# A change to a kernel

A Trainium2 kernel in Tile. Each change is traced through the code before it is run; then its result is given, and at the end why.

## The inputs

From the reference program:

~~~python
D_MODEL = 1024
BATCH = 1
SEQ = 512
DEPTH = 1
CHUNK = 64
RWKV_HEAD_DIM = 64
RWKV_WIDTH = D_MODEL
RWKV_HEADS = RWKV_WIDTH // RWKV_HEAD_DIM
CONV_WIDTH = D_MODEL
CONV_KERNEL = 31
DECAY_LORA = D_MODEL // 16
A_LORA = D_MODEL // 16
V_LORA = D_MODEL // 32
G_LORA = D_MODEL // 8
D_FF = -(-8 * D_MODEL // (3 * 256)) * 256
N_IN_COLS = 3 * RWKV_WIDTH + 2 * CONV_WIDTH + 2 * D_MODEL
RMS_EPS = 1e-6
LN_EPS = 1e-5
GN_EPS = 64e-5
kernel_name = 'rwkv7_conformer_gated_hybrid'
_drawn_inputs = setup_inputs
def setup_inputs(seed: int = 0) -> dict:
    key = jax.random.key(seed)
    ks = iter(jax.random.split(key, 48))
    def nrm(shape, scale):
        return jax.random.normal(next(ks), shape, jnp.float32) * scale
    def unif(shape, lo, hi):
        return jax.random.uniform(next(ks), shape, jnp.float32, lo, hi)
    L, D, RW, CW = DEPTH, D_MODEL, RWKV_WIDTH, CONV_WIDTH
    Lv = DEPTH - 1
    return {
        'x': nrm((BATCH, SEQ, D), 1.0),
        'pre_mix_norm': 1.0 + nrm((L, D), 0.05),
        'post_mix_norm': 1.0 + nrm((L, D), 0.05),
        'pre_ffn_norm': 1.0 + nrm((L, D), 0.05),
        'post_ffn_norm': 1.0 + nrm((L, D), 0.05),
        'w_in': nrm((L, D, N_IN_COLS), D ** -0.5),
        'mu_rkv': unif((L, 3, RW), 0.0, 1.0),
        'mu_wag': unif((L, 3, D), 0.0, 1.0),
        'decay_w0': unif((L, RW), -6.0, -1.0),
        'decay_w1': nrm((L, D, DECAY_LORA), D ** -0.5),
        'decay_w2': nrm((L, DECAY_LORA, RW), 0.5 * DECAY_LORA ** -0.5),
        'a_0': nrm((L, RW), 0.5),
        'a_1': nrm((L, D, A_LORA), D ** -0.5),
        'a_2': nrm((L, A_LORA, RW), 0.5 * A_LORA ** -0.5),
        'g_1': nrm((L, D, G_LORA), D ** -0.5),
        'g_2': nrm((L, G_LORA, RW), G_LORA ** -0.5),
        'vres_mu': unif((Lv, D), 0.0, 1.0),
        'vres_0': nrm((Lv, RW), 0.5),
        'vres_1': nrm((Lv, D, V_LORA), D ** -0.5),
        'vres_2': nrm((Lv, V_LORA, RW), 0.5 * V_LORA ** -0.5),
        'k_k': 0.85 + nrm((L, RW), 0.05),
        'k_a': 1.0 + nrm((L, RW), 0.05),
        'r_k': nrm((L, RWKV_HEADS, RWKV_HEAD_DIM), 0.1),
        'gn_w': 1.0 + nrm((L, RW), 0.05),
        'gn_b': nrm((L, RW), 0.01),
        'w_rwkv_out': nrm((L, RW, D), RW ** -0.5),
        'conv_dw': nrm((L, CONV_KERNEL, CW), CONV_KERNEL ** -0.5),
        'conv_b': nrm((L, CW), 0.01),
        'conv_ln_w': 1.0 + nrm((L, CW), 0.05),
        'conv_ln_b': nrm((L, CW), 0.01),
        'w_conv_out': nrm((L, CW, D), CW ** -0.5),
        'w_out': nrm((L, D, D), D ** -0.5),
        'ffn_w_gate': nrm((L, D, D_FF), D ** -0.5),
        'ffn_w_up': nrm((L, D, D_FF), D ** -0.5),
        'ffn_w_down': nrm((L, D_FF, D), D_FF ** -0.5),
    }
def setup_inputs(seed=0):
    import zlib
    import numpy as np
    out = dict(_drawn_inputs(seed))
    spreads = {}
    factors = {'decay_w1': 4.447, 'decay_w2': 4.448, 'gn_b': 8.0, 'conv_b': 4.913, 'conv_ln_b': 8.0}
    for name, (base, spread) in spreads.items():
        noise = np.random.default_rng([zlib.crc32(name.encode()), seed]).standard_normal(out[name].shape)
        drawn = base * np.exp(spread * noise) if base else spread * noise
        out[name] = __import__('jax').numpy.asarray(drawn.astype(out[name].dtype))
    for name, factor in factors.items():
        out[name] = (out[name] * factor).astype(out[name].dtype)
    return out
~~~

## The kernel

This version passes the check below.

~~~python
import math
from contextlib import ExitStack
import concourse.bass as bass
import concourse.tile as tile
from concourse import mybir
from concourse._compat import with_exitstack
F32 = mybir.dt.float32
F32R = mybir.dt.float32r
AF = mybir.ActivationFunctionType
ALU = mybir.AluOpType
AX = mybir.AxisListType
PSUM = bass.MemoryType.PSUM
P = 128
T = 512
D = 1024
NT = D // P
L = 64
NCH = T // L
HD = 64
B32 = 32
FF = 2816
NF = FF // P
KW = 31
WK = 4
PERIOD = 44.0
NCL = 3
CPERIOD = 96.0
CPERIOD2 = 24.0
CONV0 = 90.0
DTC = 0.6
PIN = False
POST = 30.0
LEAD = 14.0
DTF = 0.7
SOLVE = 24.0
CH0 = 0.0
CHP = 6.2
CHS = 1.4
C0 = math.exp(-0.5)
RMS_EPS = 1e-6
LN_EPS = 1e-5
GN_EPS = 64e-5
VECS = ["pre_mix_norm", "post_mix_norm", "pre_ffn_norm", "post_ffn_norm",
        "mu_r", "mu_k", "mu_v", "mu_w", "mu_a", "mu_g",
        "decay_w0", "a_0", "k_k", "k_a", "r_k", "gn_w", "gn_b",
        "conv_b", "conv_ln_w", "conv_ln_b"]
NV = len(VECS)
C_ID, C_CEN, C_BO = 0, 128, 256
C_STR, C_INC = 384, 448
C_SEL, C_SELV, C_ONE = 512, 514, 516
C_EYE, C_RST = 520, 776
NC = 776 + T
def _constants():
    import numpy as np
    c = np.zeros((P, NC), np.float32)
    p = np.arange(P)
    same = (p[:, None] // HD == p[None, :] // HD).astype(np.float32)
    c[:, C_ID:C_ID + P] = np.eye(P)
    c[:, C_CEN:C_CEN + P] = np.eye(P) - same / HD
    c[:, C_BO:C_BO + P] = same
    t = np.arange(L)
    c[:, C_STR:C_STR + L] = (p[:, None] % L) < t[None]
    c[:, C_INC:C_INC + L] = (p[:, None] % L) <= t[None]
    c[:, C_SEL:C_SEL + 2] = p[:, None] // HD == np.arange(2)[None]
    c[:, C_SELV:C_SELV + 2] = c[:, C_SEL:C_SEL + 2] / HD
    c[:, C_ONE] = 1.0 / D
    cls = (p // 8) % 4
    i, q = np.meshgrid(np.arange(B32), np.arange(8), indexing="ij")
    c[:, C_EYE:C_EYE + 256] = (i.reshape(1, -1) == 4 * q.reshape(1, -1) + cls[:, None])
    c[:, C_RST:C_RST + T] = (np.arange(T) % L != 0)[None]
    return c
@with_exitstack
def tile_hybrid_block(ctx, tc, xT, cst, prm, dwp, wl1, w2g, w_in, w_ro, w_co, w_o,
                      w_gt, w_up, w_dn, outT, dbg=None):
    nc = tc.nc
    V, G, S = nc.vector, nc.gpsimd, nc.scalar
    pinned = [False]
    class PE:
        @staticmethod
        def matmul(*a, **k):
            i = nc.tensor.matmul(*a, **k)
            return tc.keep_in_program_order(i) if pinned[0] else i
        @staticmethod
        def transpose(*a, **k):
            i = nc.tensor.transpose(*a, **k)
            return tc.keep_in_program_order(i) if pinned[0] else i
    def order(later, earlier):
        tc.add_manual_dep(later.ins, earlier.ins.name,
                          mybir.DependencyInfo(mybir.DependencyClass.NoSync,
                                               mybir.DependencyReason.DATA),
                          reason="psum accumulation order")
    cp = ctx.enter_context(tc.tile_pool(name="cp", bufs=1))
    wp = ctx.enter_context(tc.tile_pool(name="wp", bufs=3))
    tp = ctx.enter_context(tc.tile_pool(name="tp", bufs=1))
    sp = ctx.enter_context(tc.tile_pool(name="sp", bufs=2))
    pd = ctx.enter_context(tc.tile_pool(name="pd", bufs=2, space=PSUM))
    pm = ctx.enter_context(tc.tile_pool(name="pm", bufs=2, space=PSUM))
    pc = ctx.enter_context(tc.tile_pool(name="pc", bufs=1, space=PSUM))
    py = ctx.enter_context(tc.tile_pool(name="py", bufs=1, space=PSUM))
    def tmp(name, tag=None, bufs=1, cols=T):
        return tp.tile([P, cols], F32, tag=tag or name, bufs=bufs, name=name)
    def f(ap):
        return ap.bitcast(F32)
    cs = cp.tile([P, NC], F32, name="cs")
    pr = cp.tile([P, NV * NT], F32, name="pr")
    dw = cp.tile([P, NT * KW], F32, name="dw")
    drv = cp.tile([P, 7 * NT], F32, name="drv")
    ident = cs[:, C_ID:C_ID + P]
    cen = cs[:, C_CEN:C_CEN + P]
    bones = cs[:, C_BO:C_BO + P]
    m_str = cs[:, C_STR:C_STR + L]
    m_inc = cs[:, C_INC:C_INC + L]
    sel2 = cs[:, C_SEL:C_SEL + 2]
    sel2v = cs[:, C_SELV:C_SELV + 2]
    ones = cs[:, C_ONE:C_ONE + 1]
    eyeP = cs[:, C_EYE:C_EYE + 256]
    reset = cs[:, C_RST:C_RST + T]
    def vec(name, ct, lo=0, hi=P):
        j = VECS.index(name) * NT + ct
        return pr[lo:hi, j:j + 1]
    def vecs(name, n=1):
        j = VECS.index(name) * NT
        return pr[:, j:j + n * NT]
    D_OMR, D_OMK, D_OMV, D_W0H, D_A0H, D_KAH, D_KAO = range(7)
    def der(d, ct):
        return drv[:, d * NT + ct:d * NT + ct + 1]
    def split(src, hi, lo, eng=None):
        S.activation(out=hi, in_=src, func=AF.Copy)
        (eng or V).tensor_sub(lo, src, f(hi))
    def wload(wap, nk, eng=None):
        wf = wp.tile([P, nk * P], F32, tag="wf", name="wf")
        wh = wp.tile([P, nk * P], F32R, tag="wh", name="wh")
        wl = wp.tile([P, nk * P], F32R, tag="wl", name="wl")
        nc.sync.dma_start(out=wf, in_=wap)
        split(wf, wh, wl, eng)
        return wh, wl
    def acc3(ps, wh, wl, ks, rh, rl, first, last):
        n = len(ks)
        for j, k in enumerate(ks):
            a, b = wh[:, j * P:(j + 1) * P], wl[:, j * P:(j + 1) * P]
            PE.matmul(ps, lhsT=a, rhs=rh(k), start=first and j == 0, stop=False)
            PE.matmul(ps, lhsT=a, rhs=rl(k), start=False, stop=False)
            PE.matmul(ps, lhsT=b, rhs=rh(k), start=False, stop=last and j == n - 1)
    def dense(wap, rh, rl, eng=None, name="dn"):
        ps = pd.tile([P, T], F32, tag="dn", name=name)
        nk = wap.shape[1] // P
        for k0 in range(0, nk, WK):
            n = min(WK, nk - k0)
            wh, wl = wload(wap[:, k0 * P:(k0 + n) * P], n, eng)
            acc3(ps, wh, wl, range(k0, k0 + n), rh, rl, k0 == 0, k0 + n == nk)
        return ps
    def colstat(dst, src, rhs):
        for b in range(4):
            PE.matmul(dst(b), lhsT=src[:, b * P:(b + 1) * P], rhs=rhs, start=True, stop=True)
    def bcast(ps, lhs):
        for b in range(4):
            PE.matmul(ps[:, b * P:(b + 1) * P], lhsT=lhs(b), rhs=ident, start=True, stop=True)
    def bcast2(ps, r8, rx):
        S.activation(out=rx.rearrange("p (a v) -> p a v", v=HD),
                     in_=r8.unsqueeze(2).to_broadcast([P, 8, HD]), func=AF.Copy)
        bcast(ps, lambda b: rx[:, b * P:(b + 1) * P])
    def rstd_from(red, eps, n):
        a = sp.tile([P, n], F32, tag="st", bufs=6, name="ve")
        V.tensor_scalar_add(a, red, eps)
        b = sp.tile([P, n], F32, tag="st", bufs=6, name="sd")
        S.activation(out=b, in_=a, func=AF.Sqrt)
        r = sp.tile([P, n], F32, tag="st", bufs=6, name="rs")
        V.reciprocal(r, b)
        return r
    def all_rstd(ps_all, eps):
        red = sp.tile([P, 4], F32, tag="st", bufs=6, name="red")
        V.tensor_reduce(out=red, in_=ps_all, axis=AX.X, op=ALU.add)
        r = rstd_from(red, eps, 4)
        bc = pm.tile([P, T], F32, tag="sm", name="bc")
        bcast(bc, lambda b: r[:, b:b + 1].to_broadcast([P, P]))
        return bc
    ctx_h = ExitStack()
    hp = ctx_h.enter_context(tc.tile_pool(name="hp", bufs=1))
    HH = hp.tile([P, NT, T + 2], F32R, name="HH")
    HL = hp.tile([P, NT, T + 2], F32R, name="HL")
    hh = lambda k: HH[:, k, 2:T + 2]
    hl = lambda k: HL[:, k, 2:T + 2]
    hhs = lambda k: HH[:, k, 1:T + 1]
    hls = lambda k: HL[:, k, 1:T + 1]
    LH = hp.tile([P, T], F32R, name="LH")
    LL = hp.tile([P, T], F32R, name="LL")
    GH = hp.tile([P, T], F32R, name="GH")
    GL = hp.tile([P, T], F32R, name="GL")
    ctx_e = ExitStack()
    ep_ = ctx_e.enter_context(tc.tile_pool(name="early", bufs=1))
    xs = ep_.tile([P, NT, T], F32, name="xs")
    wa = ep_.tile([P, NT, 256], F32, name="wa")
    wb = ep_.tile([P, NT, 256], F32, name="wb")
    AH = ep_.tile([P, NT, 256], F32R, name="AH")
    AL = ep_.tile([P, NT, 256], F32R, name="AL")
    BH = ep_.tile([P, NT, 256], F32R, name="BH")
    BL = ep_.tile([P, NT, 256], F32R, name="BL")
    for k in range(NT):
        nc.sync.dma_start(out=xs[:, k, :], in_=xT[k * P:(k + 1) * P, :])
    nc.scalar.dma_start(out=cs, in_=cst)
    nc.scalar.dma_start(out=pr, in_=prm)
    nc.scalar.dma_start(out=wa, in_=wl1)
    nc.scalar.dma_start(out=dw, in_=dwp)
    for t_ in (HH, HL):
        G.memset(f(t_[:, :, 0:2]), 0.0)
    psx = pm.tile([P, 4, NT], F32, tag="sm", name="psx")
    for k in range(NT):
        sq = tmp("sq", bufs=2)
        S.activation(out=sq, in_=xs[:, k, :], func=AF.Square)
        colstat(lambda b: psx[:, b, k:k + 1], sq, ones)
    bcx = all_rstd(psx, RMS_EPS)
    for k in range(NT):
        V.scalar_tensor_tensor(out=xs[:, k, :], in0=xs[:, k, :], scalar=vec("pre_mix_norm", k),
                               in1=bcx, op0=ALU.mult, op1=ALU.mult)
        split(xs[:, k, :], hh(k), hl(k))
    V.tensor_scalar(out=drv[:, 0:3 * NT], in0=vecs("mu_r", 3), scalar1=-1.0, scalar2=1.0,
                    op0=ALU.mult, op1=ALU.add)
    V.tensor_scalar_mul(drv[:, 3 * NT:5 * NT], vecs("decay_w0", 2), 0.5)
    V.tensor_scalar_mul(drv[:, 5 * NT:6 * NT], vecs("k_a"), 0.5)
    V.tensor_scalar(out=drv[:, 6 * NT:7 * NT], in0=vecs("k_a"), scalar1=-0.5, scalar2=1.0,
                    op0=ALU.mult, op1=ALU.add)
    V.tensor_scalar_mul(dw, dw, 0.5)
    for (lo, hi, nm) in ((0, 64, "mu_w"), (64, 128, "mu_a"), (128, 256, "mu_g")):
        mu = vecs(nm).unsqueeze(2).to_broadcast([P, NT, hi - lo])
        V.tensor_mul(wb[:, :, lo:hi], wa[:, :, lo:hi], mu)
    V.tensor_sub(wa, wa, wb)
    split(wa, AH, AL)
    split(wb, BH, BL)
    for (lo, XH, XL) in ((0, LH, LL), (128, GH, GL)):
        ps = pd.tile([P, T], F32, tag="dn", name="lora")
        seq = []
        for k in range(NT):
            for (wh, wl, rh, rl) in ((AH, AL, hh, hl), (BH, BL, hhs, hls)):
                a, b = wh[:, k, lo:lo + P], wl[:, k, lo:lo + P]
                seq += [(a, rh(k)), (a, rl(k)), (b, rh(k))]
        for j, (w_, x_) in enumerate(seq):
            PE.matmul(ps, lhsT=w_, rhs=x_, start=j == 0, stop=j == len(seq) - 1)
        lo_f = tmp("lo_f", "ys")
        if lo == 0:
            S.activation(out=lo_f[0:64], in_=ps[0:64], func=AF.Tanh)
            S.activation(out=lo_f[64:128], in_=ps[64:128], func=AF.Copy)
        else:
            S.activation(out=lo_f, in_=ps, func=AF.Tanh, scale=0.5)
            S.activation(out=lo_f, in_=lo_f, func=AF.Identity, scale=0.5, bias=0.5)
        split(lo_f, XH, XL)
    ctx_e.close()
    ya = hp.tile([P, NT, T], F32, tag="ya", name="ya")
    ca = hp.tile([P, NT, T], F32, tag="ca", name="ca")
    cpad = []
    for j in range(2):
        t_ = hp.tile([P, KW - 1 + T], F32, tag=f"cpad{j}", bufs=1, name=f"cpad{j}")
        G.memset(t_[:, 0:KW - 1], 0.0)
        cpad.append(t_)
    ctx_w = ExitStack()
    kp = ctx_w.enter_context(tc.tile_pool(name="kp", bufs=2))
    Pbd = []
    for j in range(2):
        t_ = kp.tile([P, NCH, P], F32, tag=f"Pbd{j}", bufs=1, name=f"Pbd{j}")
        G.memset(t_, 0.0)
        Pbd.append(t_)
    Sbd = []
    for j in range(2):
        t_ = kp.tile([P, P], F32, tag=f"Sbd{j}", bufs=1, name=f"Sbd{j}")
        G.memset(t_, 0.0)
        Sbd.append(t_)
    def ktmp(name, bufs=1, cols=T):
        return kp.tile([P, cols], F32, tag=name, bufs=bufs, name=name)
    def lerp(ps, dmu, nm, ct):
        t_ = ktmp(nm, bufs=1 if nm == "mu_k" else 2)
        S.activation(out=t_, in_=ps, func=AF.Identity, scale=der(dmu, ct))
        V.scalar_tensor_tensor(out=t_[:, 1:T], in0=ps[:, 0:T - 1], scalar=vec(nm, ct),
                               in1=t_[:, 1:T], op0=ALU.mult, op1=ALU.add)
        return t_
    def ch3(ap):
        return ap.rearrange("p (c t) -> p c t", c=NCH)
    def low3(ps, h_, l_, lo, hi, cols, XH, XL):
        a, b = h_[lo:hi, cols], l_[lo:hi, cols]
        PE.matmul(ps, lhsT=a, rhs=XH[lo:hi], start=True, stop=False)
        PE.matmul(ps, lhsT=a, rhs=XL[lo:hi], start=False, stop=False)
        PE.matmul(ps, lhsT=b, rhs=XH[lo:hi], start=False, stop=True)
    E, O = slice(0, 64), slice(64, 128)
    st = [{} for _ in range(NT)]
    plan = []
    def at(ct, t):
        def add(fn):
            plan.append((ct * PERIOD + t, len(plan), fn))
            return fn
        return add
    solved = [None]
    def plan_dense(t0, dt, wap, then):
        d = {}
        def load(k0):
            d[k0] = wload(wap[:, k0 * P:(k0 + WK) * P], WK)
        def mm(k):
            if k == 0:
                d["ps"] = pd.tile([P, T], F32, tag="dn", name="dn")
            k0 = k // WK * WK
            wh, wl = d[k0]
            j = k - k0
            cols = slice(j * P, (j + 1) * P)
            acc3(d["ps"], wh[:, cols], wl[:, cols], [k], hh, hl, k == 0, k == NT - 1)
        for k0 in range(0, NT, WK):
            at(0, t0 + 3 * dt * k0 - LEAD)(lambda k0=k0: load(k0))
        for k in range(NT):
            at(0, t0 + 3 * dt * k)(lambda k=k: mm(k))
        at(0, t0 + 3 * dt * NT)(lambda: then(d["ps"]))
    DT = PERIOD / 72 * DTF
    DL = 24 * DT
    CHT = max(2 * DL + 14.0 + SOLVE, 3 * DL + 4.0) + CH0
    def plan_decay(ct):
        s_ = st[ct]
        @at(ct, 0.0)
        def _():
            w2f = wp.tile([P, 256], F32, tag="w2f", bufs=1, name="w2f")
            w2h = wp.tile([P, 256], F32R, tag="w2h", bufs=3, name="w2h")
            w2l = wp.tile([P, 256], F32R, tag="w2l", bufs=3, name="w2l")
            nc.sync.dma_start(out=w2f, in_=w2g[ct])
            split(w2f, w2h, w2l)
            s_["g2"] = (w2h, w2l)
            zw = pm.tile([P, T], F32, tag="sm", name="zw")
            low3(zw, w2h, w2l, 0, 64, slice(0, P), LH, LL)
            cum = ktmp("cum")
            S.activation(out=cum, in_=zw, func=AF.Tanh, scale=0.5, bias=der(D_W0H, ct))
            S.activation(out=cum, in_=cum, func=AF.Identity, scale=0.5, bias=0.5)
            V.tensor_tensor_scan(out=cum, data0=reset, data1=cum, initial=0.0,
                                 op0=ALU.mult, op1=ALU.add)
            ep = ktmp("ep", cols=NCH * (L + 1)).rearrange("p (c t) -> p c t", c=NCH)
            G.memset(ep[:, :, 0:1], 1.0)
            S.activation(out=ep[:, :, 1:L + 1], in_=ch3(cum), func=AF.Exp, scale=-C0)
            S.activation(out=cum, in_=cum, func=AF.Exp, scale=C0)
            dL = sp.tile([P, NCH], F32, tag="dL", bufs=3, name="dL")
            V.tensor_copy(out=dL, in_=ep[:, :, L])
            za = pm.tile([P, T], F32, tag="sm", name="za")
            low3(za, w2h, w2l, 64, 128, slice(0, P), LH, LL)
            tha = ktmp("tha")
            S.activation(out=tha, in_=za, func=AF.Tanh, scale=0.5, bias=der(D_A0H, ct))
            kf = ktmp("kf")
            S.activation(out=kf, in_=tha, func=AF.Identity, scale=der(D_KAH, ct),
                         bias=der(D_KAO, ct))
            s_.update(cum=cum, ep=ep, dL=dL, tha=tha, kf=kf)
    def plan_keys(ct):
        s_ = st[ct]
        def keys(ps):
            s_["tk"] = lerp(ps, D_OMK, "mu_k", ct)
        plan_dense(ct * PERIOD, DT, w_in[NT + ct], keys)
        @at(ct, DL + 2.0)
        def _():
            tk, kf = s_["tk"], s_["kf"]
            sq = ktmp("kkn")
            S.activation(out=sq, in_=tk, func=AF.Square, scale=vec("k_k", ct))
            ss = pm.tile([P, 4, 2], F32, tag="sm", name="ss")
            colstat(lambda b: ss[:, b, :], sq, sel2)
            n0 = sp.tile([P, 4, 2], F32, tag="n0", bufs=1, name="n0")
            V.tensor_scalar_max(n0, ss, 1e-24)
            n1 = sp.tile([P, 4, 2], F32, tag="n1", bufs=1, name="n1")
            S.activation(out=n1, in_=n0, func=AF.Sqrt)
            n2 = sp.tile([P, 4, 2], F32, tag="n2", bufs=1, name="n2")
            V.reciprocal(n2, n1)
            bc = pm.tile([P, T], F32, tag="sm", name="bck")
            bcast2(bc, n2.rearrange("p a b -> p (a b)"), ktmp("kkn"))
            s_["bc"] = bc
            V.tensor_mul(kf, kf, tk)
        @at(ct, DL + 5.0)
        def _():
            tk, kf, tha, cum, ep = (s_[n] for n in ("tk", "kf", "tha", "cum", "ep"))
            kkn = ktmp("kkn")
            V.scalar_tensor_tensor(out=kkn, in0=tk, scalar=vec("k_k", ct), in1=s_["bc"],
                                   op0=ALU.mult, op1=ALU.mult)
            AR = kp.tile([P, NCH, 3, L], F32, tag="AR", name="AR")
            bk = kp.tile([P, NCH, 2 * L], F32, tag="bk", bufs=1, name="bk")
            V.scalar_tensor_tensor(out=tha, in0=tha, scalar=1.0, in1=kkn,
                                   op0=ALU.add, op1=ALU.mult)
            V.tensor_mul(ch3(kkn), ch3(kkn), ep[:, :, 0:L])
            V.scalar_tensor_tensor(out=tha, in0=tha, scalar=-0.5, in1=cum,
                                   op0=ALU.mult, op1=ALU.mult)
            V.tensor_mul(cum, kf, cum)
            for (R, s2, lo) in ((E, 0, 0), (O, 2, L)):
                S.activation(out=AR[R, :, s2, :], in_=ch3(kkn)[R], func=AF.Copy)
                S.activation(out=bk[R, :, lo:lo + L], in_=ch3(tha)[R], func=AF.Copy)
                S.activation(out=bk[R, :, L - lo:2 * L - lo], in_=ch3(cum)[R], func=AF.Copy)
            s_.update(AR=AR, bk=bk)
    def plan_recept(ct):
        s_ = st[ct]
        def recept(ps):
            s_["tr"] = lerp(ps, D_OMR, "mu_r", ct)
        plan_dense(ct * PERIOD + DL, DT, w_in[ct], recept)
        @at(ct, 2 * DL + 1.5)
        def _():
            tr = s_["tr"]
            V.tensor_mul(s_["AR"][:, :, 1, :], ch3(tr), s_["ep"][:, :, 1:L + 1])
            V.scalar_tensor_tensor(out=tr, in0=tr, scalar=vec("r_k", ct), in1=s_["kf"],
                                   op0=ALU.mult, op1=ALU.mult)
    def plan_inner(ct):
        s_ = st[ct]
        def inner(hc, par):
            if hc == 0 and par == 0:
                s_["Mt"] = kp.tile([P, NCH, L], F32, tag="Mt", bufs=1, name="Mt")
                s_["GR"] = kp.tile([P, NCH, 2, L], F32, tag="GR", name="GR")
            Mt, GR, AR, bk = (s_[n] for n in ("Mt", "GR", "AR", "bk"))
            cc = slice(hc * 4, hc * 4 + 4)
            R, Q, c0 = ((E, O, 0), (O, E, L))[par]
            ps = pm.tile([P, 4, P], F32, tag="sm", name="gps")
            for c in range(4):
                PE.matmul(ps[:, c, :], lhsT=bk[R, hc * 4 + c, :],
                          rhs=AR[R, hc * 4 + c, par:par + 2, :], start=True, stop=True)
            sm = lambda rows: m_str[rows].unsqueeze(1).to_broadcast([64, 4, L])
            V.tensor_mul(Mt[R, cc, :], ps[R, :, c0:c0 + L], sm(R))
            V.tensor_mul(AR[Q, cc, 2 * par, :], ps[Q, :, c0:c0 + L], sm(Q))
            V.tensor_mul(GR[:, cc, par, :], ps[:, :, L - c0:2 * L - c0],
                         m_inc.unsqueeze(1).to_broadcast([P, 4, L]))
        for j, (hc, par) in enumerate(((0, 0), (0, 1), (1, 0), (1, 1))):
            at(ct, 2 * DL + 3.0 + 2.0 * j)(lambda hc=hc, par=par: inner(hc, par))
        @at(ct, 2 * DL + 2.0)
        def _():
            bkT = kp.tile([P, NCH, P], F32, tag="bkT", name="bkT")
            for hc in range(2):
                ps = pm.tile([P, 4, P], F32, tag="sm", name="tps")
                for c in range(4):
                    PE.transpose(ps[:, c, :], s_["bk"][:, hc * 4 + c, :], ident)
                S.activation(out=bkT[:, hc * 4:hc * 4 + 4, :], in_=ps, func=AF.Copy)
            s_["bkT"] = bkT
    def plan_solve(ct):
        s_ = st[ct]
        @at(ct, 2 * DL + 11.0)
        def _():
            Mt = s_["Mt"]
            for q in (1, 3):
                R = slice(q * B32, (q + 1) * B32)
                S.activation(out=Mt[R, :, 0:B32], in_=Mt[R, :, B32:L], func=AF.Copy)
            Mo = kp.tile([P, B32, B32], F32, tag="Mo", bufs=1, name="Mo")
            V.transpose(out=Mo.rearrange("p a b -> p (a b)"),
                        in_=Mt[:, :, 0:B32].rearrange("p c t -> p t c").unsqueeze(2)
                        .to_broadcast([P, B32, 4, NCH]))
            Ps = kp.tile([P, B32, 8], F32, tag="Ps", bufs=1, name="Ps")
            S.activation(out=Ps.rearrange("p a b -> p (a b)"), in_=eyeP, func=AF.Copy)
            s_.update(Mo=Mo, Ps=Ps)
        def step(j):
            Mo, Ps = s_["Mo"], s_["Ps"]
            q0 = j // 4
            n = 8 - q0
            tt = kp.tile([P, j, n], F32, tag="tt", bufs=2, name="tt")
            V.tensor_mul(tt, Mo[:, j, 0:j].unsqueeze(2).to_broadcast([P, j, n]),
                         Ps[:, j, q0:8].unsqueeze(1).to_broadcast([P, j, n]))
            solved[0] = V.tensor_add(Ps[:, 0:j, q0:8], Ps[:, 0:j, q0:8], tt)
        for j in range(B32 - 1, 0, -1):
            at(ct, 2 * DL + 12.0 + SOLVE * (B32 - 1 - j) / B32)(lambda j=j: step(j))
        @at(ct, 2 * DL + 12.2 + SOLVE)
        def _():
            Mt, Ps = s_["Mt"], s_["Ps"]
            P32 = kp.tile([P, NCH, B32], F32, tag="P32", bufs=1, name="P32")
            V.transpose(out=P32.rearrange("p c (q k) -> p q k c", q=8),
                        in_=Ps.rearrange("p i q -> p q i"))
            P32T = kp.tile([P, NCH, B32], F32, tag="P32T", bufs=1, name="P32T")
            V.transpose(out=P32T.rearrange("p c t -> p (c t)"),
                        in_=P32.rearrange("p c t -> p (c t)"))
            Wt = kp.tile([P, NCH, B32], F32, tag="Wt", bufs=1, name="Wt")
            R1 = [slice(h * 64, h * 64 + 32) for h in range(2)]
            R2 = [slice(h * 64 + 32, h * 64 + 64) for h in range(2)]
            for h in range(2):
                ps = pm.tile([P, NCH, B32], F32, tag="sb", bufs=1, name="wps")
                for c in range(NCH):
                    PE.matmul(ps[R2[h], c, :], lhsT=Mt[R1[h], c, B32:L], rhs=P32T[R1[h], c, :],
                              start=True, stop=True)
                S.activation(out=Wt[R2[h]], in_=ps[R2[h]], func=AF.Copy)
            pb = Pbd[ct % 2]
            for q in range(4):
                R = slice(q * B32, (q + 1) * B32)
                S.activation(out=pb[R, :, q * B32:(q + 1) * B32], in_=P32[R], func=AF.Copy)
            for h in range(2):
                ps = pm.tile([P, NCH, B32], F32, tag="sb", bufs=1, name="xps")
                for c in range(NCH):
                    PE.matmul(ps[R1[h], c, :], lhsT=Wt[R2[h], c, :], rhs=P32[R2[h], c, :],
                              start=True, stop=True)
                S.activation(out=pb[R1[h], :, h * 64 + 32:h * 64 + 64], in_=ps[R1[h]],
                             func=AF.Copy)
            s_["pb"] = pb
    def plan_values(ct):
        s_ = st[ct]
        def values(ps):
            s_["bv"] = lerp(ps, D_OMV, "mu_v", ct)
        plan_dense(ct * PERIOD + 2 * DL, DT, w_in[2 * NT + ct], values)
        @at(ct, 3 * DL + 3.0)
        def _():
            tv = s_["bv"]
            UV = kp.tile([P, NCH, 2, L], F32, tag="UV", name="UV")
            ps = pm.tile([P, NCH, L], F32, tag="sb", bufs=1, name="vps")
            for c in range(NCH):
                for par, Q in ((0, O), (1, E)):
                    PE.matmul(ps[Q, c, :], lhsT=tv[:, c * L:(c + 1) * L],
                              rhs=cen[:, par * 64:par * 64 + 64], start=True, stop=True)
            S.activation(out=UV[O, :, 0, :], in_=ps[O], func=AF.Copy)
            S.activation(out=UV[E, :, 1, :], in_=ps[E], func=AF.Copy)
            G.memset(UV[E, 0, 0, :], 0.0)
            G.memset(UV[O, 0, 1, :], 0.0)
            ps = pm.tile([P, T], F32, tag="sb", bufs=1, name="bps")
            PE.matmul(ps, lhsT=bones, rhs=s_["tr"], start=True, stop=True)
            V.tensor_mul(tv, ps, tv)
            s_["UV"] = UV
    def plan_chain(ct):
        s_ = st[ct]
        def step(c):
            AR, UV = s_["AR"], s_["UV"]
            if c == 0:
                s_["yp"] = py.tile([P, NCH, L], F32, tag="y", name="yp")
                s_["last"] = None
            zt = pc.tile([P, 3, L], F32, tag="ch", name="zt")
            for par, R in ((0, E), (1, O)):
                PE.matmul(zt[R, 0, :], lhsT=AR[:, c, 2 * par, :], rhs=UV[:, c, par, :],
                          start=True, stop=True)
            zs = sp.tile([P, L], F32, tag="zs", name="zs")
            S.activation(out=zs, in_=zt[:, 0, :], func=AF.Copy)
            s_.update(zt=zt, zs=zs)
        def step1(c):
            UV, pb, zt, zs = (s_[n] for n in ("UV", "pb", "zt", "zs"))
            PE.matmul(zt[:, 1, :], lhsT=pb[:, c, :], rhs=zs, start=True, stop=True)
            for par, R in ((0, E), (1, O)):
                S.activation(out=UV[R, c, par, :], in_=zt[R, 1, :], func=AF.Copy)
        def step2(c):
            bkT, UV, dL, zt = (s_[n] for n in ("bkT", "UV", "dL", "zt"))
            if c < NCH - 1:
                for par, R in ((0, E), (1, O)):
                    PE.matmul(zt[R, 2, :], lhsT=bkT[:, c, par * 64:par * 64 + 64],
                              rhs=UV[:, c, par, :], start=True, stop=True)
                for par, R in ((0, E), (1, O)):
                    o_ = UV[R, c + 1, par, :]
                    if c == 0:
                        V.tensor_scalar_mul(o_, zt[R, 2, :], dL[R, c:c + 1])
                    else:
                        V.scalar_tensor_tensor(out=o_, in0=zt[R, 2, :], scalar=dL[R, c:c + 1],
                                               in1=s_["SdL"][R], op0=ALU.mult, op1=ALU.add)
        def step3(c):
            AR, GR, UV, dL, yp = (s_[n] for n in ("AR", "GR", "UV", "dL", "yp"))
            seq = []
            if c > 0:
                seq.append(PE.matmul(yp[:, c, :], lhsT=Sbd[c % 2], rhs=AR[:, c, 1, :],
                                     start=True, stop=False, skip_group_check=True))
            for par, R in ((0, E), (1, O)):
                seq.append(PE.matmul(yp[R, c, :], lhsT=UV[:, c, par, :], rhs=GR[:, c, par, :],
                                     start=c == 0, stop=True, skip_group_check=True))
            for a_ in seq:
                if s_["last"] is not None:
                    order(a_, s_["last"])
                s_["last"] = a_
            if c < NCH - 1:
                sb = Sbd[(c + 1) % 2]
                if c + 1 < NCH - 1:
                    s_["SdL"] = sp.tile([P, L], F32, tag="SdL", name="SdL")
                for par, R in ((0, E), (1, O)):
                    if c + 1 < NCH - 1:
                        S.activation(out=s_["SdL"][R], in_=UV[R, c + 1, par, :],
                                     func=AF.Identity, scale=dL[R, c + 1:c + 2])
                    S.activation(out=sb[R, par * 64:par * 64 + 64], in_=UV[R, c + 1, par, :],
                                 func=AF.Copy)
        for c in range(NCH):
            for j, fn in enumerate((step, step1, step2, step3)):
                at(ct, CHT + CHP * c + CHS * j)(lambda c=c, fn=fn: fn(c))
    def plan_finish(ct):
        s_ = st[ct]
        @at(ct, CHT + CHP * NCH + 0.3)
        def _():
            yp = s_["yp"].rearrange("p c t -> p (c t)")
            sq = ktmp("sqy")
            S.activation(out=sq, in_=yp, func=AF.Square)
            ys = tmp("ys")
            S.activation(out=ys, in_=yp, func=AF.Identity, scale=vec("gn_w", ct))
            ss = pm.tile([P, 4, 2], F32, tag="fi", bufs=1, name="ssy")
            colstat(lambda b: ss[:, b, :], sq, sel2v)
            r = rstd_from(ss.rearrange("p a b -> p (a b)"), GN_EPS, 8)
            bc = pm.tile([P, T], F32, tag="fi", bufs=1, name="bcy")
            bcast2(bc, r, ktmp("sqy"))
            V.tensor_mul(ys, ys, bc)
            V.scalar_tensor_tensor(out=ys, in0=ys, scalar=vec("gn_b", ct), in1=s_["bv"],
                                   op0=ALU.add, op1=ALU.add)
            gp = pm.tile([P, T], F32, tag="fi", bufs=1, name="gp")
            low3(gp, *s_["g2"], 0, P, slice(P, 2 * P), GH, GL)
            V.tensor_mul(ya[:, ct, :], ys, gp)
            s_.clear()
    TM = (NT - 1) * PERIOD + CHT + CHP * NCH + 4.0
    def conv_at(ct):
        return CONV0 + min(ct, NCL) * CPERIOD + max(ct - NCL, 0) * CPERIOD2
    def plan_conv(ct):
        cv = {}
        t0 = conv_at(ct)
        cb = cpad[ct % 2]
        def gate(ps):
            cv["th"] = tmp("th")
            S.activation(out=cv["th"], in_=ps, func=AF.Tanh, scale=0.5)
        def value(ps):
            V.scalar_tensor_tensor(out=cb[:, KW - 1:], in0=cv["th"], scalar=1.0,
                                   in1=ps, op0=ALU.add, op1=ALU.mult)
        dc = 24 * DTC
        plan_dense(t0 - 2 * dc - 1.0, DTC, w_in[4 * NT + ct], gate)
        plan_dense(t0 - dc - 1.0, DTC, w_in[3 * NT + ct], value)
        o_ = ca[:, ct, :]
        tap = lambda j: dw[:, ct * KW + j:ct * KW + j + 1]
        def step(j):
            if j == 0:
                a_ = V.tensor_scalar(out=o_, in0=cb[:, 0:T], scalar1=tap(0),
                                     scalar2=vec("conv_b", ct), op0=ALU.mult, op1=ALU.add)
            else:
                a_ = V.scalar_tensor_tensor(out=o_, in0=cb[:, j:j + T], scalar=tap(j), in1=o_,
                                            op0=ALU.mult, op1=ALU.add)
            if solved[0] is not None:
                order(a_, solved[0])
        for j in range(KW):
            at(0, t0 + 0.01 + j * (conv_at(ct + 1) - t0 - 1.0) / KW)(lambda j=j: step(j))
    for ct in range(NT):
        for pl in (plan_decay, plan_keys, plan_recept, plan_inner, plan_solve, plan_values,
                   plan_chain, plan_finish, plan_conv):
            pl(ct)
    ctx_m = ExitStack()
    mid = {}
    @at(0, TM)
    def _():
        ctx_w.close()
        mp = ctx_m.enter_context(tc.tile_pool(name="mp", bufs=1))
        mid["mp"] = mp
        xp = ctx.enter_context(tc.tile_pool(name="xp", bufs=1, side="right"))
        mid["xp"] = xp
        mid["SC"] = mp.tile([P, NT, T], F32, tag="m0", name="SC")
        mid["T1"] = mp.tile([P, NT, T], F32, tag="m1", name="T1")
        mid["YH"] = xp.tile([P, NT, T], F32R, tag="x", name="YH")
        mid["YL"] = mp.tile([P, NT, T], F32R, tag="m2", name="YL")
    def gate_c(m):
        pz = dense(w_in[6 * NT + m], hh, hl)
        S.activation(out=mid["SC"][:, m, :], in_=pz, func=AF.Sigmoid)
    def gate_r(m):
        pz = dense(w_in[5 * NT + m], hh, hl)
        S.activation(out=mid["T1"][:, m, :], in_=pz, func=AF.Sigmoid)
        pq = dense(w_ro[m], lambda k: mid["YH"][:, k, :], lambda k: mid["YL"][:, k, :])
        V.tensor_mul(mid["T1"][:, m, :], mid["T1"][:, m, :], pq)
    for m in range(NT):
        at(0, TM + 1.0 + POST + 5.2 * m)(lambda m=m: gate_c(m))
        at(0, TM + 2.0 + 3.0 * m)(
            lambda m=m: split(ya[:, m, :], mid["YH"][:, m, :], mid["YL"][:, m, :]))
        at(0, TM + 43.0 + POST + 10.4 * m)(lambda m=m: gate_r(m))
    TC = max(conv_at(NT), TM + 2.0)
    @at(0, TC + 1.0)
    def _():
        psl = pm.tile([P, 4, NT], F32, tag="sm", name="psl")
        for k in range(NT):
            colstat(lambda b: psl[:, b, k:k + 1], ca[:, k, :], ones)
        mean = sp.tile([P, 4], F32, tag="st", bufs=6, name="mean")
        V.tensor_reduce(out=mean, in_=psl, axis=AX.X, op=ALU.add)
        bcm = pm.tile([P, T], F32, tag="sm", name="bcm")
        bcast(bcm, lambda b: mean[:, b:b + 1].to_broadcast([P, P]))
        psv = pm.tile([P, 4, NT], F32, tag="sm", name="psv")
        for k in range(NT):
            V.tensor_sub(ca[:, k, :], ca[:, k, :], bcm)
            sq = tmp("sqc", "sq", 2)
            S.activation(out=sq, in_=ca[:, k, :], func=AF.Square)
            colstat(lambda b: psv[:, b, k:k + 1], sq, ones)
        bcv = all_rstd(psv, LN_EPS)
        CH = hp.tile([P, NT, T], F32R, tag="ya", name="CH")
        CL = mid["mp"].tile([P, NT, T], F32R, tag="m3", name="CL")
        for k in range(NT):
            V.scalar_tensor_tensor(out=ca[:, k, :], in0=ca[:, k, :],
                                   scalar=vec("conv_ln_w", k), in1=bcv,
                                   op0=ALU.mult, op1=ALU.mult)
            S.activation(out=ca[:, k, :], in_=ca[:, k, :], func=AF.Silu,
                         bias=vec("conv_ln_b", k))
            split(ca[:, k, :], CH[:, k, :], CL[:, k, :])
        mid["CH"], mid["CL"] = CH, CL
    def merge(m):
        pq = dense(w_co[m], lambda k: mid["CH"][:, k, :], lambda k: mid["CL"][:, k, :])
        if m == 0:
            mid["MH"] = hp.tile([P, NT, T], F32R, tag="ca", name="MH")
            mid["ML"] = mid["mp"].tile([P, NT, T], F32R, tag="m2", name="ML")
        g1 = mid["SC"][:, m, :]
        V.tensor_mul(g1, g1, pq)
        V.tensor_add(g1, g1, mid["T1"][:, m, :])
        split(g1, mid["MH"][:, m, :], mid["ML"][:, m, :])
    for m in range(NT):
        at(0, max(TC + 15.0, TM + POST + 130.0) + 5.2 * m)(lambda m=m: merge(m))
    for t_, _, fn in sorted(plan, key=lambda e: e[:2]):
        pinned[0] = PIN and t_ < TM
        fn()
    pinned[0] = False
    MH, ML, xp = mid["MH"], mid["ML"], mid["xp"]
    mo = xp.tile([P, NT, T], F32, tag="x", name="mo")
    psn = pm.tile([P, 4, NT], F32, tag="sm", name="psn")
    for m in range(NT):
        ps = dense(w_o[m], lambda k: MH[:, k, :], lambda k: ML[:, k, :])
        S.activation(out=mo[:, m, :], in_=ps, func=AF.Copy)
        sq = tmp("sqm", "sq", 2)
        S.activation(out=sq, in_=ps, func=AF.Square)
        colstat(lambda b: psn[:, b, m:m + 1], sq, ones)
    ctx_m.close()
    ctx_h.close()
    fp = ctx.enter_context(tc.tile_pool(name="fp", bufs=1))
    FHH = fp.tile([P, NT, T], F32R, tag="fhh", name="FHH")
    FHL = fp.tile([P, NT, T], F32R, name="FHL")
    FH = fp.tile([P, NF, T], F32R, name="FH")
    FL = fp.tile([P, NF, T], F32R, name="FL")
    bc = all_rstd(psn, RMS_EPS)
    psn2 = pm.tile([P, 4, NT], F32, tag="sm", name="psn2")
    for m in range(NT):
        xr = tmp("xr", "ga", 2)
        nc.sync.dma_start(out=xr, in_=xT[m * P:(m + 1) * P, :])
        V.scalar_tensor_tensor(out=mo[:, m, :], in0=mo[:, m, :], scalar=vec("post_mix_norm", m),
                               in1=bc, op0=ALU.mult, op1=ALU.mult)
        V.tensor_add(mo[:, m, :], mo[:, m, :], xr)
        sq = tmp("sqn", "sq", 2)
        S.activation(out=sq, in_=mo[:, m, :], func=AF.Square)
        colstat(lambda b: psn2[:, b, m:m + 1], sq, ones)
    bc = all_rstd(psn2, RMS_EPS)
    for m in range(NT):
        t_ = tmp("h2", "th")
        V.scalar_tensor_tensor(out=t_, in0=mo[:, m, :], scalar=vec("pre_ffn_norm", m),
                               in1=bc, op0=ALU.mult, op1=ALU.mult)
        split(t_, FHH[:, m, :], FHL[:, m, :])
    fh = lambda k: FHH[:, k, :]
    fl = lambda k: FHL[:, k, :]
    for m in range(NF):
        pg = dense(w_gt[m], fh, fl)
        sg = tmp("sg", "ga", 2)
        S.activation(out=sg, in_=pg, func=AF.Silu)
        pu = dense(w_up[m], fh, fl)
        V.tensor_mul(sg, sg, pu)
        split(sg, FH[:, m, :], FL[:, m, :])
    psn = pm.tile([P, 4, NT], F32, tag="sm", name="psn3")
    dn = fp.tile([P, NT, T], F32, tag="fhh", name="dn")
    for m in range(NT):
        ps = dense(w_dn[m], lambda k: FH[:, k, :], lambda k: FL[:, k, :])
        S.activation(out=dn[:, m, :], in_=ps, func=AF.Copy)
        sq = tmp("sqf", "sq", 2)
        S.activation(out=sq, in_=ps, func=AF.Square)
        colstat(lambda b: psn[:, b, m:m + 1], sq, ones)
    bc = all_rstd(psn, RMS_EPS)
    for m in range(NT):
        V.scalar_tensor_tensor(out=dn[:, m, :], in0=dn[:, m, :], scalar=vec("post_ffn_norm", m),
                               in1=bc, op0=ALU.mult, op1=ALU.mult)
        V.tensor_add(dn[:, m, :], dn[:, m, :], mo[:, m, :])
        nc.sync.dma_start(out=outT[m * P:(m + 1) * P, :], in_=dn[:, m, :])
def _mtiles(w):
    k, m = w.shape
    return w.reshape(k // P, P, m // P, P).transpose(2, 1, 0, 3).reshape(m // P, P, k)
def _cols(v):
    return v.reshape(NT, P).T
def _layout(inputs):
    import numpy as np
    a = {n: np.asarray(v) for n, v in inputs.items()}
    vecs = []
    for n in VECS:
        if n in ("mu_r", "mu_k", "mu_v"):
            v = a["mu_rkv"][0, "rkv".index(n[3])]
        elif n in ("mu_w", "mu_a", "mu_g"):
            v = a["mu_wag"][0, "wag".index(n[3])]
        else:
            v = a[n][0].reshape(-1)
        vecs.append(_cols(v))
    low = np.concatenate([a["decay_w1"][0], a["a_1"][0], a["g_1"][0]], axis=1)
    w2a2 = np.concatenate([a["decay_w2"][0], a["a_2"][0]], axis=0)
    w2g = np.concatenate([w2a2.reshape(P, NT, P), a["g_2"][0].reshape(P, NT, P)], axis=2)
    lay = {
        "xT": a["x"][0].T,
        "cst": _constants(),
        "prm": np.concatenate(vecs, axis=1),
        "dwp": a["conv_dw"][0].reshape(KW, NT, P).transpose(2, 1, 0).reshape(P, NT * KW),
        "wl1": low.reshape(NT, P, 256).transpose(1, 0, 2).reshape(P, NT * 256),
        "w2g": w2g.transpose(1, 0, 2),
        "w_in": _mtiles(a["w_in"][0]),
        "w_ro": _mtiles(a["w_rwkv_out"][0]),
        "w_co": _mtiles(a["w_conv_out"][0]),
        "w_o": _mtiles(a["w_out"][0]),
        "w_gt": _mtiles(a["ffn_w_gate"][0]),
        "w_up": _mtiles(a["ffn_w_up"][0]),
        "w_dn": _mtiles(a["ffn_w_down"][0]),
    }
    return {n: np.ascontiguousarray(v) for n, v in lay.items()}
def kernel(**inputs):
    import numpy as _np
    import concourse.bacc as _bacc
    import concourse.tile as _tile
    from concourse import mybir as _mybir
    from concourse.bass_utils import run_bass_kernel_spmd as _run
    nc = _bacc.Bacc("TRN2", target_bir_lowering=False, num_devices=1)
    arrays, args = {}, []
    for name, a in _layout(inputs).items():
        arrays[f"in_{name}_dram"] = a
        args.append(nc.dram_tensor(f"in_{name}_dram", a.shape, _mybir.dt.from_np(a.dtype),
                                   kind="ExternalInput").ap())
    out = nc.dram_tensor("out_0_dram", (D, T), F32, kind="ExternalOutput").ap()
    with _tile.TileContext(nc) as tc:
        tile_hybrid_block(tc, *args, out)
    r = _run(nc, [arrays], core_ids=[0])
    return _np.ascontiguousarray(r.results[0]["out_0_dram"].T)[None]
~~~

## The check

Each version is built for the chip and then run in the instruction-level simulator with its race detector on. The run must end, and the outputs must be finite and agree with the reference within bounds. A version can fail by a data race, a semaphore race, a deadlock, NaN or inf, wrong values, a read of memory that it has not written, or a refusal by the build. The simulator fills memory that was never written with NaN and refuses most reads of bytes that still belong to an earlier tile. Tile gives a tile its slot at its first write; tiles of one tag take their slots in the order in which the code first writes them, while other ready work may be reordered; a deadlock over slots is found when the kernel is built.

## Change 1, to the kernel above

~~~diff
--- before.py
+++ after.py
@@ -22,17 +22,20 @@
 NF = FF // P
 KW = 31
 WK = 4
-PERIOD = 44.0
-NCL = 3
+WB = 3
+PERIOD = 46.0
+NCL = 4
 CPERIOD = 96.0
-CPERIOD2 = 24.0
+CPERIOD2 = 46.0
+DTZ = 0.25
 CONV0 = 90.0
 DTC = 0.6
 PIN = False
-POST = 30.0
+POST = 2.0
+TZO = 0.0
 LEAD = 14.0
 DTF = 0.7
-SOLVE = 24.0
+SOLVE = 14.0
 CH0 = 0.0
 CHP = 6.2
 CHS = 1.4
@@ -90,7 +93,7 @@
                                                mybir.DependencyReason.DATA),
                           reason="psum accumulation order")
     cp = ctx.enter_context(tc.tile_pool(name="cp", bufs=1))
-    wp = ctx.enter_context(tc.tile_pool(name="wp", bufs=3))
+    wp = ctx.enter_context(tc.tile_pool(name="wp", bufs=WB))
     tp = ctx.enter_context(tc.tile_pool(name="tp", bufs=1))
     sp = ctx.enter_context(tc.tile_pool(name="sp", bufs=2))
     pd = ctx.enter_context(tc.tile_pool(name="pd", bufs=2, space=PSUM))
@@ -251,6 +254,8 @@
         t_ = hp.tile([P, KW - 1 + T], F32, tag=f"cpad{j}", bufs=1, name=f"cpad{j}")
         G.memset(t_[:, 0:KW - 1], 0.0)
         cpad.append(t_)
+    ctx_q = ExitStack()
+    kq = ctx_q.enter_context(tc.tile_pool(name="kq", bufs=1))
     ctx_w = ExitStack()
     kp = ctx_w.enter_context(tc.tile_pool(name="kp", bufs=2))
     Pbd = []
@@ -264,7 +269,8 @@
         G.memset(t_, 0.0)
         Sbd.append(t_)
     def ktmp(name, bufs=1, cols=T):
-        return kp.tile([P, cols], F32, tag=name, bufs=bufs, name=name)
+        pool = kp if name == "sqy" or name == "mu_v" else kq
+        return pool.tile([P, cols], F32, tag=name, bufs=bufs, name=name)
     def lerp(ps, dmu, nm, ct):
         t_ = ktmp(nm, bufs=1 if nm == "mu_k" else 2)
         S.activation(out=t_, in_=ps, func=AF.Identity, scale=der(dmu, ct))
@@ -287,7 +293,8 @@
             return fn
         return add
     solved = [None]
-    def plan_dense(t0, dt, wap, then):
+    halves = []
+    def plan_dense(t0, dt, wap, then, rh=hh, rl=hl):
         d = {}
         def load(k0):
             d[k0] = wload(wap[:, k0 * P:(k0 + WK) * P], WK)
@@ -298,9 +305,10 @@
             wh, wl = d[k0]
             j = k - k0
             cols = slice(j * P, (j + 1) * P)
-            acc3(d["ps"], wh[:, cols], wl[:, cols], [k], hh, hl, k == 0, k == NT - 1)
+            acc3(d["ps"], wh[:, cols], wl[:, cols], [k], rh, rl, k == 0, k == NT - 1)
         for k0 in range(0, NT, WK):
-            at(0, t0 + 3 * dt * k0 - LEAD)(lambda k0=k0: load(k0))
+            halves.append((t0 + 3 * dt * k0, len(halves), t0 + 3 * dt * (k0 + WK - 1),
+                           lambda k0=k0: load(k0)))
         for k in range(NT):
             at(0, t0 + 3 * dt * k)(lambda k=k: mm(k))
         at(0, t0 + 3 * dt * NT)(lambda: then(d["ps"]))
@@ -575,9 +583,10 @@
             low3(gp, *s_["g2"], 0, P, slice(P, 2 * P), GH, GL)
             V.tensor_mul(ya[:, ct, :], ys, gp)
             s_.clear()
+    TZ = NT * PERIOD + TZO
     TM = (NT - 1) * PERIOD + CHT + CHP * NCH + 4.0
     def conv_at(ct):
-        return CONV0 + min(ct, NCL) * CPERIOD + max(ct - NCL, 0) * CPERIOD2
+        return CONV0 + min(ct, NCL) * CPERIOD + (max(ct - NCL, 0) // 2) * CPERIOD2
     def plan_conv(ct):
         cv = {}
         t0 = conv_at(ct)
@@ -588,9 +597,10 @@
         def value(ps):
             V.scalar_tensor_tensor(out=cb[:, KW - 1:], in0=cv["th"], scalar=1.0,
                                    in1=ps, op0=ALU.add, op1=ALU.mult)
-        dc = 24 * DTC
-        plan_dense(t0 - 2 * dc - 1.0, DTC, w_in[4 * NT + ct], gate)
-        plan_dense(t0 - dc - 1.0, DTC, w_in[3 * NT + ct], value)
+        dt = DTC if ct < NCL else DTZ
+        td = t0 - 1.0 - 48 * dt * (2 - (ct - NCL) % 2 if ct >= NCL else 1)
+        plan_dense(td, dt, w_in[4 * NT + ct], gate)
+        plan_dense(td + 24 * dt, dt, w_in[3 * NT + ct], value)
         o_ = ca[:, ct, :]
         tap = lambda j: dw[:, ct * KW + j:ct * KW + j + 1]
         def step(j):
@@ -603,7 +613,7 @@
             if solved[0] is not None:
                 order(a_, solved[0])
         for j in range(KW):
-            at(0, t0 + 0.01 + j * (conv_at(ct + 1) - t0 - 1.0) / KW)(lambda j=j: step(j))
+            at(0, t0 + 0.01 + j * (CPERIOD - 1.0 if ct < NCL else CPERIOD2 - 1.0) / KW)(lambda j=j: step(j))
     for ct in range(NT):
         for pl in (plan_decay, plan_keys, plan_recept, plan_inner, plan_solve, plan_values,
                    plan_chain, plan_finish, plan_conv):
@@ -617,24 +627,25 @@
         mid["mp"] = mp
         xp = ctx.enter_context(tc.tile_pool(name="xp", bufs=1, side="right"))
         mid["xp"] = xp
-        mid["SC"] = mp.tile([P, NT, T], F32, tag="m0", name="SC")
         mid["T1"] = mp.tile([P, NT, T], F32, tag="m1", name="T1")
         mid["YH"] = xp.tile([P, NT, T], F32R, tag="x", name="YH")
         mid["YL"] = mp.tile([P, NT, T], F32R, tag="m2", name="YL")
-    def gate_c(m):
-        pz = dense(w_in[6 * NT + m], hh, hl)
-        S.activation(out=mid["SC"][:, m, :], in_=pz, func=AF.Sigmoid)
-    def gate_r(m):
-        pz = dense(w_in[5 * NT + m], hh, hl)
-        S.activation(out=mid["T1"][:, m, :], in_=pz, func=AF.Sigmoid)
-        pq = dense(w_ro[m], lambda k: mid["YH"][:, k, :], lambda k: mid["YL"][:, k, :])
-        V.tensor_mul(mid["T1"][:, m, :], mid["T1"][:, m, :], pq)
+    def gate_c(m, ps):
+        tag = ("mu_k", "kkn", "tha", "cum", "kf", "ep", "mu_r", "mu_r")[m]
+        mid["SC", m] = kq.tile([P, T], F32, tag=tag, bufs=2 if tag == "mu_r" else 1, name="SC")
+        S.activation(out=mid["SC", m], in_=ps, func=AF.Sigmoid)
+    def gate_r(m, ps):
+        S.activation(out=mid["T1"][:, m, :], in_=ps, func=AF.Sigmoid)
+    def out_r(m, ps):
+        V.tensor_mul(mid["T1"][:, m, :], mid["T1"][:, m, :], ps)
     for m in range(NT):
-        at(0, TM + 1.0 + POST + 5.2 * m)(lambda m=m: gate_c(m))
+        plan_dense(TZ + 24 * DTZ * m, DTZ, w_in[6 * NT + m], lambda ps, m=m: gate_c(m, ps))
         at(0, TM + 2.0 + 3.0 * m)(
             lambda m=m: split(ya[:, m, :], mid["YH"][:, m, :], mid["YL"][:, m, :]))
-        at(0, TM + 43.0 + POST + 10.4 * m)(lambda m=m: gate_r(m))
-    TC = max(conv_at(NT), TM + 2.0)
+        plan_dense(TM + POST + 48 * DTZ * m, DTZ, w_in[5 * NT + m], lambda ps, m=m: gate_r(m, ps))
+        plan_dense(TM + POST + 48 * DTZ * m + 24 * DTZ, DTZ, w_ro[m], lambda ps, m=m: out_r(m, ps),
+                   lambda k: mid["YH"][:, k, :], lambda k: mid["YL"][:, k, :])
+    TC = max(conv_at(NT - 1) + CPERIOD2 + 0.1, TM + 2.0)
     @at(0, TC + 1.0)
     def _():
         psl = pm.tile([P, 4, NT], F32, tag="sm", name="psl")
@@ -661,17 +672,24 @@
                          bias=vec("conv_ln_b", k))
             split(ca[:, k, :], CH[:, k, :], CL[:, k, :])
         mid["CH"], mid["CL"] = CH, CL
-    def merge(m):
-        pq = dense(w_co[m], lambda k: mid["CH"][:, k, :], lambda k: mid["CL"][:, k, :])
+    def merge(m, pq):
         if m == 0:
             mid["MH"] = hp.tile([P, NT, T], F32R, tag="ca", name="MH")
             mid["ML"] = mid["mp"].tile([P, NT, T], F32R, tag="m2", name="ML")
-        g1 = mid["SC"][:, m, :]
+        g1 = mid["SC", m]
         V.tensor_mul(g1, g1, pq)
         V.tensor_add(g1, g1, mid["T1"][:, m, :])
         split(g1, mid["MH"][:, m, :], mid["ML"][:, m, :])
     for m in range(NT):
-        at(0, max(TC + 15.0, TM + POST + 130.0) + 5.2 * m)(lambda m=m: merge(m))
+        plan_dense(max(TC + 15.0, TM + POST + 16 * 24 * DTZ) + 24 * DTZ * m, DTZ, w_co[m],
+                   lambda ps, m=m: merge(m, ps),
+                   lambda k: mid["CH"][:, k, :], lambda k: mid["CL"][:, k, :])
+    halves.sort(key=lambda e: e[:2])
+    for i, (t_, _, _, fn) in enumerate(halves):
+        t_ -= LEAD
+        if i >= WB:
+            t_ = max(t_, max(e[2] for e in halves[:i - WB + 1]) + 0.001)
+        at(0, t_)(fn)
     for t_, _, fn in sorted(plan, key=lambda e: e[:2]):
         pinned[0] = PIN and t_ < TM
         fn()
@@ -686,6 +704,7 @@
         S.activation(out=sq, in_=ps, func=AF.Square)
         colstat(lambda b: psn[:, b, m:m + 1], sq, ones)
     ctx_m.close()
+    ctx_q.close()
     ctx_h.close()
     fp = ctx.enter_context(tc.tile_pool(name="fp", bufs=1))
     FHH = fp.tile([P, NT, T], F32R, tag="fhh", name="FHH")
~~~

### Trace

1. The diff, in its order.
- Constants: `WB = 3`, `PERIOD` 46, `NCL` 4, `CPERIOD2` 46, `DTZ` 0.25, `POST` 2, `TZO` 0, `SOLVE` 14. These only move positions in the traced order. `wp` keeps 3 bufs.
- New pool `kq` between `hp` and `kp`. `ktmp` places all tags but `sqy` and `mu_v` in it.
- `plan_dense` takes `rh`, `rl`, and weight loads go through `halves`.
- Conv: taps and denses of tiles 4 to 7 are paired and use `cpad[ct % 2]`.
- The mid phase drops `m0`. `SC` becomes eight `kq` tiles, and `gate_c`, `gate_r`, `out_r` and `merge` become planned denses.
- A load loop over `halves`, and `ctx_q.close()`.

2. Times needed later. DT = 46/72·0.7 = 0.4472 and DL = 10.733. CHT = max(21.47+14+14, 36.2) = 49.47. TM = 322 + 49.47 + 49.6 + 4 = 425.07. TZ = 368.

3. Pool nesting. Opening order on the left is hp, kq, kp, and `ctx_w.close()` at TM removes the top before `mp` opens. At the end `ctx_m`, `ctx_q`, `ctx_h` close in reverse order. `xp` is on the right side. Nesting holds.

4. Space, in bytes per partition.
- cp 7008, wp 18432+7168 = 25600, tp 12288, sp about 1400.
- hp: 32896 + 8192 + 32768 + 4336 = 78192.
- kq: seven 2048 slots plus ep 2080 = 16416.
- kp: mu_v 4096, sqy 2048, Pbd 8192, Sbd 1024, AR 12288, bk 4096, Mt 2048, GR 8192, bkT 8192, Mo 4096, Ps 1024, tt 608, P32/P32T/Wt 3072, UV 8192 = 67168.
- First phase: about 208100. The Trainium skill's SBUF page gives about 208 KiB usable, 212992, so it fits. This phase only divides the old pool in two.
- After TM: 7008+25600+12288+1400+78192+16416+49152+16384 = 206440. It also fits.

5. Do the `SC` tiles take kq slots from live temporaries? `gate_c(0)` runs at 374. For ct = 7, `mu_k`, `kkn`, `tha` and `cum` end at 322+15.7 = 337.7. `kf` and `ep` end at 322+22.97 = 345.0. `tr` (`mu_r`) is last read by `rhs=s_["tr"]` at 322+35.2 = 357.2. All reads are traced before 374, and each tag's slot waits for its release. `mu_v` and `sqy` are in `kp` and end at 421.4, before 425.07. This closes.

6. PSUM tag `dn`, 2 bufs: can three denses be open?
- The heads' denses end at 354.2. Conv 3 runs 348.2 to 377, and gate_c runs 368 to 416.
- gate_r/out_r run 427.07 to 523.07. Conv 4 and 5 run 449 to 473, and conv 6 and 7 run 495 to 519.
- Merge starts at max(566.1+15, 523.07) = 581.1.
- At most two streams overlap. At a handover the previous tile's reader depends only on matmuls already traced. No slot cycle appears.

7. Weight loads: can `mm` find `d[k0]` missing? Load i is placed `LEAD` before its half's start or, from the fourth load on, just after the last use of half i−3 or earlier where that is later. The worst mix is dt 0.6 beside 0.25: a slow half starting at t is last used at t+5.4. The three fast halves following it start at δ, δ+3 and δ+6 after t, so the third starts at t+6 or later. With 0.25 beside 0.25, last use is +2.25 and the third later half starts at +3 or more. Every load precedes its first matmul.

8. Conv buffers. `conv_at` gives 90, 186, 282, 378, 474, 474, 520, 520. Conv 4 and 6 share `cpad[0]`.
- Conv 5's `value` writes `cpad[1]` at 473. Conv 3's last tap is 378.01+30·95/31 = 469.9. Safe.
- Conv 6: td = 520−1−12·2 = 495, so `value` writes `cb[:, KW - 1:]` at 495+6+6 = 507. Conv 4's tap j is at 474.01+45j/31, and j = 23 is at 507.4. Taps 23 to 30 of conv 4 therefore read conv 6's data. They are ordered by the traced order, finite and wrong, in `ca[:, 4, :]`.
- Conv 7's `value` at 519 follows conv 5's last tap at 517.6. Safe.

9. Who writes `YH` and `YL` before `out_r` reads them? The only writer is `split(ya[:, m, :], mid["YH"][:, m, :], mid["YL"][:, m, :])` at `TM + 2.0 + 3.0 * m`. The reader is the dense at `TM + POST + 48 * DTZ * m + 24 * DTZ`, which for m = 0 starts at TM+8, with `mm(k)` at TM+8+0.75k.
- k = 0: read TM+8, write TM+2.
- k = 1: read TM+8.75, write TM+5.
- k = 2: read TM+9.5, write TM+8.
- k = 3: read TM+10.25, write TM+11. The read is traced first.
- k = 7: read TM+13.25, write TM+23.

10. Does anything close that? `YH` is allocated at TM as a fresh `xp` tile and `YL` as a fresh `mp` tile, with no memset. Dependencies follow the traced order, so the matmul on slice 3 gets no wait on a later split; that split instead waits for the matmul. Slices 3 to 7 of both tiles are read unwritten. The bytes either were never written or belonged to closed `kp` tiles. The old code started `w_ro` at TM+43+POST, well after the last split.

11. Other reads. m = 1's out_r starts at TM+20, where slice 7 (TM+23) is read at TM+25.25, so it is written by then. Merge reads `CH`/`CL` after TC+1, since it starts at TC+15. `T1` is written by `gate_r` before `out_r` multiplies it. `MH` with tag `ca` is first written after `CH` is made.

12. Weighing. Step 9 is certain on every schedule, because program order itself puts the read before the write, and it is met while the kernel runs. The overwritten conv buffer of step 8 would show only in a final comparison. The forecast is a read of `YH`/`YL` slices that were not yet written.

Verdict before the run: it reads memory that it has not written, or goes out of bounds (chance of passing: 2 in 100).

### Result

The version read memory that it had not written, or went out of bounds.

~~~text
RuntimeError: Attempt to read data for sbuf tensor YH_5755 (id: 939) accessed memory that's potentially conflicting with
  - UV_4957 (line 493, id: 812)
  - P32_5147 (line 458, id: 850)
  - P32T_5149 (line 461, id: 851)
~~~

## Trying a fix

Steps 9 and 10 found this: YH_5755 is read before its splits, where bytes of UV_4957, P32_5147 and P32T_5149 from closed `kp` lay. The splits must precede `w_ro`, which pacing them at `3 * DTZ` supplies. Step 8's early overwrite of `cpad[0]` is mended too, by ending taps sooner.

~~~diff
--- before.py
+++ after.py
@@ -614,5 +614,5 @@
                 order(a_, solved[0])
         for j in range(KW):
-            at(0, t0 + 0.01 + j * (CPERIOD - 1.0 if ct < NCL else CPERIOD2 - 1.0) / KW)(lambda j=j: step(j))
+            at(0, t0 + 0.01 + j * (CPERIOD - 1.0 if ct < NCL else CPERIOD2 - 1.0 - 48 * DTZ) / KW)(lambda j=j: step(j))
     for ct in range(NT):
         for pl in (plan_decay, plan_keys, plan_recept, plan_inner, plan_solve, plan_values,
@@ -641,5 +641,5 @@
     for m in range(NT):
         plan_dense(TZ + 24 * DTZ * m, DTZ, w_in[6 * NT + m], lambda ps, m=m: gate_c(m, ps))
-        at(0, TM + 2.0 + 3.0 * m)(
+        at(0, TM + 2.0 + 3 * DTZ * m)(
             lambda m=m: split(ya[:, m, :], mid["YH"][:, m, :], mid["YL"][:, m, :]))
         plan_dense(TM + POST + 48 * DTZ * m, DTZ, w_in[5 * NT + m], lambda ps, m=m: gate_r(m, ps))
~~~

The last split now stands at TM+7.25, before the first `w_ro` matmul at TM+8, and `ya[:, 7, :]` is finished at 421.4. Conv 4's last tap falls at 505.95, before conv 6's `value` at 507. No tile, load or byte is added, so the space total stays. What remains is a numeric fault in the merge that the stopped run never reached; nothing in the recount points to one. Chance of passing: 88 in 100.

The patched version passed the check.

The run confirms that both hunks together pass; it does not prove the tap hunk alone, since no run had reached that fault, and the patched version was not run on a chip. The patch cures both faults: each split and each tap now comes before what needs it. It gives up the wider spacing of the splits and the last 12 units of the tap window of tiles 4 to 7. The times of the loads and denses stay as the change set them.

## Why change 1 failed

The deciding rule comes from the code: dependencies follow the order in which `sorted(plan, ...)` calls the functions, so a read called before its write has nothing to wait for. In the older kernel the first `w_ro` dense was traced at `TM + 43.0 + POST`, after every split.

The second fault has the mirrored rule: a tap called after the next `value` into its `cpad` reads the new data, ordered and finite but wrong.

A chip would be harmed too (not run): the matmuls would take old bytes as activations in program order, giving a wrong first tile of the `w_ro` product, which the later `w_o` denses would carry into every output tile.

The trace in hindsight. The forecast was right. Step 9 decided it, by setting the split times against the `w_ro` read times, and step 10 ruled out a fill or a dependency that would save the read. The result settles the doubt of step 10 for `YH`: bytes of closed-pool tiles lie there. For `YL` it settles nothing.

Step 8 named a second fault, which the failing run did not reach. The patched version lacks it by the recount: the last tap of conv 4 stands before the `value` of conv 6, and the last tap of conv 5, also at 505.95, before the `value` of conv 7 at 519.

To carry over. When a dense becomes a time-planned one and its start moves earlier, compute the traced time of each slice's read and of the write that fills it. Do the same for shared buffers such as `cpad` when their periods change.
